# A change to a kernel

A Trainium2 kernel in Tile. Each change is traced through the code before it is run; then its result is given, and at the end why.

## The inputs

From the reference program:

~~~python
D_MODEL = 1024
BATCH = 1
SEQ = 512
DEPTH = 2
CTX_LEN = 256
GRID_W = 64
SSD_D_INNER = 2 * D_MODEL
SSD_HEADDIM = 64
SSD_HEADS = SSD_D_INNER // SSD_HEADDIM
SSD_GROUPS = 8
SSD_HPG = SSD_HEADS // SSD_GROUPS
SSD_STATE = 128
SSD_CONV = 5
SSD_CHUNK = 128
SSD_GN = SSD_GROUPS * SSD_STATE
XBC_WIDTH = SSD_D_INNER + 2 * SSD_GN
POOL_WIDTH = D_MODEL
POOL_WINDOWS = (2, 4, 8, 16)
POOL_GROUP = POOL_WIDTH // len(POOL_WINDOWS)
FFN_HIDDEN = -(-(8 * D_MODEL) // (3 * 256)) * 256
IN_COLS = SSD_D_INNER + XBC_WIDTH + 2 * SSD_HEADS + POOL_WIDTH + 2 * D_MODEL
IN_SPLITS = (SSD_D_INNER,
             SSD_D_INNER + XBC_WIDTH,
             SSD_D_INNER + XBC_WIDTH + 2 * SSD_HEADS,
             SSD_D_INNER + XBC_WIDTH + 2 * SSD_HEADS + POOL_WIDTH)
EPS = 1e-6
kernel_name = "hybrid_ssd_pool_dit_block"
_drawn_inputs = setup_inputs
def setup_inputs(seed: int = 0) -> dict:
    key = jax.random.key(seed)
    ks = jax.random.split(key, 24)
    f32 = jnp.float32
    def nrm(k, shape, scale):
        return jax.random.normal(k, shape, f32) * scale
    H = SSD_HEADS
    dt0 = jnp.exp(jax.random.uniform(ks[10], (DEPTH, 2, H), f32, minval=math.log(1e-3), maxval=math.log(1e-1)))
    return {
        "x": nrm(ks[0], (BATCH, SEQ, D_MODEL), 1.0),
        "c": nrm(ks[1], (BATCH, D_MODEL), 1.0),
        "ctx": nrm(ks[2], (BATCH, CTX_LEN, D_MODEL), 1.0),
        "c_ctx": nrm(ks[3], (D_MODEL,), 1.0),
        "w_ada": nrm(ks[4], (DEPTH, D_MODEL, 6 * D_MODEL), 0.5 * D_MODEL ** -0.5),
        "b_ada": nrm(ks[5], (DEPTH, 6 * D_MODEL), 0.02),
        "g_mix": 1.0 + nrm(ks[6], (DEPTH, D_MODEL), 0.05),
        "w_in": nrm(ks[7], (DEPTH, D_MODEL, IN_COLS), D_MODEL ** -0.5),
        "conv_w": nrm(ks[8], (DEPTH, SSD_CONV, XBC_WIDTH), SSD_CONV ** -0.5),
        "conv_b": nrm(ks[9], (DEPTH, XBC_WIDTH), 0.02),
        "dt_bias": dt0 + jnp.log(-jnp.expm1(-dt0)),
        "a_log": jnp.log(jax.random.uniform(ks[11], (DEPTH, 2, H), f32, minval=1.0, maxval=16.0)),
        "d_skip": 1.0 + nrm(ks[12], (DEPTH, 2, H), 0.05),
        "ssd_norm_w": 1.0 + nrm(ks[13], (DEPTH, SSD_D_INNER), 0.05),
        "w_ssd_out": nrm(ks[14], (DEPTH, SSD_D_INNER, D_MODEL), SSD_D_INNER ** -0.5),
        "pool_w": nrm(ks[15], (DEPTH, len(POOL_WINDOWS), POOL_GROUP, POOL_GROUP), POOL_GROUP ** -0.5),
        "pool_scale": 1.0 + nrm(ks[16], (DEPTH, POOL_WIDTH), 0.1),
        "w_pool_out": nrm(ks[17], (DEPTH, POOL_WIDTH, D_MODEL), POOL_WIDTH ** -0.5),
        "w_out": nrm(ks[18], (DEPTH, D_MODEL, D_MODEL), D_MODEL ** -0.5),
        "g_ffn": 1.0 + nrm(ks[19], (DEPTH, D_MODEL), 0.05),
        "w_gate_up": nrm(ks[20], (DEPTH, D_MODEL, 2 * FFN_HIDDEN), D_MODEL ** -0.5),
        "w_down": nrm(ks[21], (DEPTH, FFN_HIDDEN, D_MODEL), FFN_HIDDEN ** -0.5),
        "g_final": 1.0 + nrm(ks[22], (D_MODEL,), 0.05),
    }
def setup_inputs(seed=0):
    import zlib
    import numpy as np
    out = dict(_drawn_inputs(seed))
    spreads = {}
    factors = {'ctx': 8.0,
     'c_ctx': 6.357,
     'g_mix': 2.716,
     'conv_b': 8.0,
     'd_skip': 8.0,
     'ssd_norm_w': 4.934,
     'pool_scale': 2.696,
     'g_ffn': 2.734}
    for name, (base, spread) in spreads.items():
        noise = np.random.default_rng([zlib.crc32(name.encode()), seed]).standard_normal(out[name].shape)
        drawn = base * np.exp(spread * noise) if base else spread * noise
        out[name] = __import__('jax').numpy.asarray(drawn.astype(out[name].dtype))
    for name, factor in factors.items():
        out[name] = (out[name] * factor).astype(out[name].dtype)
    return out
~~~

## The kernel

This version passes the check below. Parts that the changes do not touch are left out, as marked.

~~~python
from contextlib import ExitStack
import numpy as np
import concourse.bass as bass
import concourse.tile as tile
from concourse import mybir
from concourse._compat import with_exitstack
F32 = mybir.dt.float32
F32R = mybir.dt.float32r
AF = mybir.ActivationFunctionType
ALU = mybir.AluOpType
PSUM = bass.MemoryType.PSUM
DRAM = bass.MemoryType.DRAM
P = 128
LAT, CTX = 512, 256
W = LAT + CTX
KT = 8
CO = 514
CW = CO + CTX
GROUPS = 8
EPS = 1e-6
HID = 2816
HT = HID // P
FPARTS = ((0, 8), (8, 8), (16, 6))
C_GMIX, C_GFFN, C_CW, C_CB, C_D0, C_D1 = 0, 8, 16, 176, 208, 224
C_SW, C_PS, C_BADA, C_DTB, C_ALOG, C_GFIN = 240, 256, 264, 312, 313, 377
NPK = 385
M_ID, M_LE, M_GE, M_GT, M_LT, M_ONE, M_MEAN, M_GMEAN = (i * P for i in range(8))
LOG1P = (0.999999999271439, -0.4999998172448636, 0.33332569182057536, -0.2498739275057332,
         0.19891537473050444, -0.16108631911400692, 0.12425102890284874, -0.0825353315392931,
         0.04155762209256862, -0.01344483078864869, 0.0020376904634758827)
SLOT = 2600.0
class _W:
    def __init__(self, k, src, n, lo):
        self.k, self.src, self.n, self.lo, self.t = k, src, n, lo, None
    def get(self):
        if self.t is None:
            self.t = self.k.load_w(self.src, self.n, self.lo)
        return self.t
class _K:
    def __init__(self, ctx, tc):
        self.tc, self.nc = tc, tc.nc
        self.uid = 0
        self.side, self.t = [], 0.0
        self.cst = ctx.enter_context(self.pool("cst", 1))
        self.wp = ctx.enter_context(self.pool("wp", 2))
        self.ps = ctx.enter_context(tc.tile_pool(name="ps", bufs=1, space=PSUM))
        self.dr = ctx.enter_context(tc.tile_pool(name="dr", bufs=1, space=DRAM))
    def pool(self, name, bufs, side="left"):
        return self.tc.tile_pool(name=name, bufs=bufs, side=side, reuse_waits="tile")
    def nm(self, s):
        self.uid += 1
        return f"{s}_{self.uid}"
    def tile(self, pool, tag, bufs, shape, dt=F32):
        return pool.tile(shape, dt, tag=tag, bufs=bufs, name=self.nm(tag))
    def psum(self, tag):
        return self.ps.tile([P, 512], F32, tag=tag, bufs={"pl": 2, "py": 2}.get(tag, 1), name=self.nm(tag))
    def dscr(self, name, shape):
        return self.dr.tile(shape, F32, tag=name, name=name)
    def load_w(self, src, n, lo_eng):
        nc = self.nc
        raw = self.tile(self.wp, "raw", 3, [P, 1024])
        nc.sync.dma_start(raw[:, :n], src)
        hi = self.tile(self.wp, "whi", 2, [P, 1024], F32R)
        lo = self.tile(self.wp, "wlo", 2, [P, 1024], F32R)
        with self.tc.high_priority():
            nc.scalar.copy(hi[:, :n], raw[:, :n])
            e = nc.vector if lo_eng == "V" else nc.gpsimd
            e.tensor_tensor(lo[:, :n], raw[:, :n], hi[:, :n].bitcast(F32), op=ALU.subtract)
        return hi, lo
    def W(self, src, n=1024, lo="V"):
        return _W(self, src, n, lo)
    def tick(self):
        self.t = 0.0
        for g in list(self.side):
            if next(g, StopIteration) is StopIteration:
                self.side.remove(g)
    def drain(self):
        while self.side:
            self.tick()
    def mm3(self, o, w, off, act, c0, c1, first, last, m=P):
        T = self.nc.tensor
        hi, lo = w.get()
        wh, wl = hi[:, off:off + m], lo[:, off:off + m]
        ah, al = act
        T.matmul(o, wh, ah[:, c0:c1], start=first, stop=False)
        T.matmul(o, wl, ah[:, c0:c1], start=False, stop=False)
        T.matmul(o, wh, al[:, c0:c1], start=False, stop=last)
        self.t += 3 * (c1 - c0) / 2.37
        if self.t >= SLOT:
            self.tick()
    def run(self, items, nxt=None):
        for i, it in enumerate(items):
            it["w"].get()
            n = items[i + 1]["w"] if i + 1 < len(items) else nxt
            if n is not None:
                n.get()
            acts, m = it["acts"], it.get("m", P)
            offs = it.get("offs") or [k * m for k in range(len(acts))]
            for c0, c1 in it["rg"]:
                if c0 >= LAT:
                    o = self.psum("pc")[:m, :c1 - c0]
                else:
                    o = self.psum("pl")[:m, :c1 - c0]
                for k, a in enumerate(acts):
                    self.mm3(o, it["w"], offs[k], a, c0, c1, k == 0, k == len(acts) - 1, m)
                it["ev"](o, c0, c1)
FULL = ((0, LAT), (LAT, W))
LATR = ((0, LAT),)
CTXR = ((LAT, W),)
HALVES = (((0, 256),), ((256, 512),))
@with_exitstack
def tile_hybrid_ssd_pool_dit(ctx, tc, xin, cond, wada, pk, win, wdt, wso, wpw, wpo, wo, wgu, wdn,
                             masks, rcount, out):
    nc = tc.nc
    V, A, G, T = nc.vector, nc.scalar, nc.gpsimd, nc.tensor
    K = _K(ctx, tc)
    ctx.enter_context(tc.manual_schedule(engines={mybir.EngineType.PE}))
    cst = K.cst
    mk = cst.tile([P, 8 * P], F32, name="mk")
    nc.sync.dma_start(mk[:], masks)
    ident = mk[:, M_ID:M_ID + P]
    epst = cst.tile([P, 1], F32, name="epst")
    V.memset(epst[:], EPS)
    cnd = cst.tile([P, KT, 2], F32, name="cnd")
    nc.sync.dma_start(cnd[:], cond)
    scnd = cst.tile([P, KT, 32], F32, name="scnd")
    V.memset(scnd[:], 0.0)
    A.activation(scnd[:, :, 0:2], cnd[:], AF.Silu)
    pks, mods, dsk, aneg = [], [], [], []
    for l in range(2):
        t = cst.tile([P, NPK], F32, name=f"pk{l}")
        nc.sync.dma_start(t[:], pk[l])
        pks.append(t)
        mods.append(cst.tile([P, 6, KT, 2], F32, name=f"mod{l}"))
        d = cst.tile([P, 16], F32, name=f"dsk{l}")
        G.tensor_tensor(d[:], t[:, C_D0:C_D0 + 16], t[:, C_D1:C_D1 + 16], op=ALU.add)
        dsk.append(d)
        a = cst.tile([P, 64], F32, name=f"aneg{l}")
        A.activation(a[:], t[:, C_ALOG:C_ALOG + 64], AF.Exp)
        G.tensor_scalar(a[:], a[:], -1.0, 0.0, op0=ALU.mult, op1=ALU.add)
        aneg.append(a)
    scaled = {1: C_GMIX, 4: C_GFFN}
    def adaln_section(l, s, pool, bufs):
        acc = K.psum("py")[:, :256]
        for k in range(KT):
            for hf in range(2):
                w = K.tile(pool, "wada", bufs, [P, 512])
                c0 = s * 1024 + hf * 512
                nc.sync.dma_start(w[:], wada[l, k * P:(k + 1) * P, c0:c0 + 512])
                for q in range(2):
                    j = 2 * hf + q
                    T.matmul(acc[32 * j:32 * j + 32, :], scnd[:, k, :], w[:, q * 256:(q + 1) * 256],
                             start=k == 0, stop=k == KT - 1, tile_position=(0, 32 * j), skip_group_check=True)
                yield
        row = K.tile(pool, "adarow", 1, [P, 256])
        V.tensor_copy(row[:], acc)
        yield
        tp = K.psum("py")
        for h in range(2):
            T.transpose(tp[:, h * P:(h + 1) * P], row[:, h * P:(h + 1) * P], ident)
        m = mods[l][:, s]
        b = pks[l][:, C_BADA + s * KT:C_BADA + (s + 1) * KT]
        for h in range(2):
            V.tensor_tensor(m[:, h::2, :],
                            tp[:, h * P:(h + 1) * P].rearrange("p (j c) -> p j c", c=32)[:, :, 0:2],
                            b[:, h::2].unsqueeze(2).to_broadcast([P, 4, 2]), op=ALU.add)
        if s in scaled:
            g = pks[l][:, scaled[s]:scaled[s] + KT].unsqueeze(2).to_broadcast([P, KT, 2])
            V.scalar_tensor_tensor(m, m, 1.0, g, op0=ALU.add, op1=ALU.mult)
        yield
    def adaln(secs, pool, bufs):
        for l, s in secs:
            yield from adaln_section(l, s, pool, bufs)
    class Rms:
        def __init__(self, pool, c0, c1, eng=V):
            self.pool, self.c0, self.c1, self.acc, self.eng = pool, c0, c1, None, eng
            self.r = None
        def add(self, t):
            c0, c1 = self.c0, self.c1
            q = K.tile(self.pool, "tmp", 4, [P, W])
            A.activation(q[:, c0:c1], t[:, c0:c1], AF.Square)
            if self.acc is None:
                self.acc = q
            else:
                self.eng.tensor_tensor(self.acc[:, c0:c1], self.acc[:, c0:c1], q[:, c0:c1], op=ALU.add)
        def fin(self, mask, early=False):
            c0, c1 = self.c0, self.c1
            r = K.tile(self.pool, "tmp", 4, [P, W])
            self.r = r
            for a in range(c0, c1, 512):
                b = min(c1, a + 512)
                o = K.psum("pcb")[:, :b - a]
                T.matmul(o, mk[:, mask:mask + P], self.acc[:, a:b], start=True, stop=True)
                ld = A.preload_act_table_set("natural_log_exp_and_others")
                tc.keep_in_program_order(ld)
                with tc.issue_after(ld.ins):
                    A.activation(r[:, a:b], o, AF.Ln, bias=epst[:])
                A.activation(r[:, a:b], r[:, a:b], AF.Exp, scale=-0.5)
                yield
    def norm_apply(rms, xt, acts, l, s, j):
        c0, c1 = rms.c0, rms.c1
        if rms.r is None:
            for _ in rms.fin(M_MEAN):
                pass
        r = rms.r
        for k in range(KT):
            t = K.tile(rms.pool, "tmp", 4, [P, W])
            hi, lo = acts[k]
            sh = mods[l][:, s, k, j:j + 1]
            V.scalar_tensor_tensor(t[:, c0:c1], xt[k][:, c0:c1], mods[l][:, s + 1, k, j:j + 1], r[:, c0:c1],
                                   op0=ALU.mult, op1=ALU.mult)
            A.activation(hi[:, c0:c1], t[:, c0:c1], AF.Identity, bias=sh)
            V.scalar_tensor_tensor(lo[:, c0:c1], t[:, c0:c1], sh, hi[:, c0:c1].bitcast(F32),
                                   op0=ALU.add, op1=ALU.subtract)
    def norm_gen(rms, *a):
        yield
        norm_apply(rms, *a)
    def pairs(pool, n=KT):
        return [(K.tile(pool, "h", 16, [P, W], F32R), K.tile(pool, "h", 16, [P, W], F32R)) for _ in range(n)]
    def split(t, hi, lo, n):
        A.copy(hi[:, :n], t[:, :n])
        V.tensor_tensor(lo[:, :n], t[:, :n], hi[:, :n].bitcast(F32), op=ALU.subtract)
    def pool_path(l, acts, cx, dp, first, nxt):
        n = W if cx else LAT
        rg = FULL if cx else LATR
        mdram, D = [], {}
        with K.pool(f"pp{l}", 2) as pp:
            if cx:
                K.side.append(adaln([(0, 2), (0, 4), (0, 3), (0, 5)], pp, 3))
            us = []
            for i in range(2):
                u = pp.tile([P, 912], F32, tag="pu", name=K.nm("pu"))
# ... lines 233 to 236 left out
                G.memset(u[:, 904:912], 0.0)
                us.append((u, ul))
            rcs, pms, qs, ths = {}, {}, {}, {}
            def u_item(i):
                gi = i // 2
                u, ul = us[i % 2]
                def ev(o, c0, c1):
                    if c0 == 0:
                        A.copy(ul[:, :, 8:72], o.rearrange("p (r w) -> p r w", w=64))
                    else:
                        A.copy(u[:, 648:904], o)
                    if c1 == n:
                        fin()
                def fin():
                    if gi not in rcs:
                        rcs[gi] = K.tile(pp, "rc", 2, [P, W])
                        nc.sync.dma_start(rcs[gi][:, :n], rcount[gi:gi + 1, :n].to_broadcast([P, n]))
                    rc = rcs[gi]
                    s = K.tile(pp, "sw", 2, [P, 912])
                    e = 912 if cx else 640
                    V.tensor_tensor(s[:, :e - 1], u[:, :e - 1], u[:, 1:e], op=ALU.add)
                    ln = e - 1
                    for st in range(1, gi + 1):
                        sh = 1 << st
                        ln -= sh
                        G.tensor_tensor(s[:, :ln], s[:, :ln], s[:, sh:sh + ln], op=ALU.add)
                    pm = K.tile(pp, "pm", 2, [P, W])
                    o = 8 - (1 << gi)
                    r3 = lambda t: t[:, :LAT].rearrange("p (r w) -> p r w", w=64)
                    V.tensor_tensor(r3(pm), s[:, :640].rearrange("p (r w) -> p r w", w=80)[:, :, o:o + 64], r3(rc),
                                    op=ALU.mult)
                    V.tensor_tensor(r3(pm), r3(pm), ul[:, :, 8:72], op=ALU.subtract)
                    if cx:
                        V.tensor_tensor(pm[:, LAT:], s[:, 640 + o:640 + o + CTX], rc[:, LAT:], op=ALU.mult)
                        V.tensor_tensor(pm[:, LAT:], pm[:, LAT:], u[:, 648:904], op=ALU.subtract)
                    pms[i] = (K.tile(pp, "pq", 20, [P, W], F32R), K.tile(pp, "pq", 20, [P, W], F32R))
                    split(pm, *pms[i], n)
                return dict(w=first if i == 0 and first else K.W(win[l, 48 + i]), acts=acts, rg=rg, ev=ev)
            pww = {}
            def pw_item(gi, ct):
# ... lines 277 to 281 left out
                def ev(o, c0, c1):
                    if c0 == 0:
                        qs[qi] = (K.tile(pp, "pq", 20, [P, W], F32R), K.tile(pp, "pq", 20, [P, W], F32R),
                                  K.tile(pp, "pm", 2, [P, W]))
                    hi, lo, t = qs[qi]
                    A.activation(t[:, c0:c1], o, AF.Copy, scale=pks[l][:, C_PS + qi:C_PS + qi + 1])
                    if c1 == n:
                        split(t, hi, lo, n)
                return dict(w=pww[r], acts=[pms[2 * gi], pms[2 * gi + 1]], offs=[base, base + P], rg=rg, ev=ev)
            def gp_item(c):
                def ev(o, c0, c1):
                    if c0 == 0:
                        ths[c] = K.tile(pp, "th", 3, [P, W])
                    A.activation(ths[c][:, c0:c1], o, AF.Tanh, scale=0.5)
                return dict(w=K.W(win[l, 64 + c]), acts=acts, rg=rg, ev=ev)
            def po_item(c):
                def ev(o, c0, c1):
                    th = ths[c]
                    V.scalar_tensor_tensor(th[:, c0:c1], th[:, c0:c1], 1.0, o, op0=ALU.add, op1=ALU.mult)
                    if c1 == n:
                        d = K.dscr(f"m{c}", [P, W])
                        nc.sync.dma_start(d[:, :n], th[:, :n])
                        mdram.append(d)
                return dict(w=K.W(wpo[l, c]), acts=[qs[k][:2] for k in range(KT)], rg=rg, ev=ev)
            def dt_item():
                def ev(o, c0, c1):
                    if c0 == 0:
                        D["tp"] = tc.tile_pool(name=f"dtmp{l}", bufs=1, reuse_waits="tile")
                        D["tpp"] = D["tp"].__enter__()
                        D["raw"] = D["tpp"].tile([64, W], F32, name=K.nm("dtraw"))
                    A.activation(D["raw"][:, c0:c1], o, AF.Identity, bias=pks[l][:64, C_DTB:C_DTB + 1])
                return dict(w=K.W(wdt[l], 512), acts=acts, m=64, rg=FULL, ev=ev)
            gp = [gp_item(c) for c in range(KT)]
            K.run([u_item(i) for i in range(8)] + [dt_item()], gp[0]["w"])
            K.side.append(dt_gen(l, D, dp))
            pw = lambda gi: [pw_item(gi, 0), pw_item(gi, 1)]
            K.run([gp[0]] + pw(0) + pw(1) + [gp[1]] + pw(2) + pw(3) + [gp[2]])
            po = [po_item(c) for c in range(KT)]
            seq = []
            for c in range(KT):
                seq.append(po[c])
                if c + 3 < KT:
                    seq.append(gp[c + 3])
            K.run(seq, nxt)
            K.drain()
            D["tp"].__exit__(None, None, None)
        return mdram, D
    def dt_gen(l, D, dp):
        tp = D["tpp"]
        raw = D["raw"]
        yield
        t = K.psum("ptr")
        for c in range(6):
            T.transpose(t[:, c * 64:(c + 1) * 64], raw[:, c * P:(c + 1) * P], ident[:64, :64])
        v = tp.tile([P, 384], F32, name=K.nm("dtv"))
        V.tensor_copy(v[:], t[:, :384])
        e = tp.tile([P, 384], F32, name=K.nm("dte"))
        V.tensor_scalar(e[:], v[:], -1.0, 0.0, op0=ALU.mult, op1=ALU.add)
        V.tensor_tensor(e[:], e[:], v[:], op=ALU.min)
        A.activation(e[:], e[:], AF.Exp)
        q = tp.tile([P, 384], F32, name=K.nm("dtq"))
        V.tensor_scalar(q[:], e[:], LOG1P[10], 0.0, op0=ALU.mult, op1=ALU.add)
        for k in range(9, -1, -1):
            V.scalar_tensor_tensor(q[:], q[:], LOG1P[k], e[:], op0=ALU.add, op1=ALU.mult)
        dt = dp.tile([P, 6, 64], F32, name=K.nm("dt"))
        V.scalar_tensor_tensor(dt[:].rearrange("p a b -> p (a b)"), v[:], 0.0, q[:], op0=ALU.max, op1=ALU.add)
        da = tp.tile([P, 2, 6, 32], F32, name=K.nm("da"))
        V.tensor_tensor(da[:].rearrange("p d c h -> p c d h"),
                        dt[:].rearrange("p c (d h) -> p c d h", d=2),
                        aneg[l][:].rearrange("p (d h) -> p d h", d=2).unsqueeze(1).to_broadcast([P, 6, 2, 32]),
                        op=ALU.mult)
        for _ in range(5):
            yield
        daf = da[:].rearrange("p d c h -> p (d c h)")
        cum = K.psum("ptr")
        T.matmul(cum[:, :192], mk[:, M_LE:M_LE + P], daf[:, :192], start=True, stop=True)
        T.matmul(cum[:, 192:384], mk[:, M_GE:M_GE + P], daf[:, 192:], start=True, stop=True)
        aj = dp.tile([P, 6, 64], F32, name=K.nm("aj"))
        A.copy(aj[:].rearrange("p c (d h) -> p c d h", d=2),
               cum[:, :384].rearrange("p (d c h) -> p c d h", d=2, c=6))
        tot = K.psum("pst")
        T.matmul(tot[:, :384], mk[:, M_ONE:M_ONE + P], daf, start=True, stop=True)
        dec = dp.tile([P, 2, 6, 32], F32, name=K.nm("dec"))
        A.activation(dec[:].rearrange("p d c h -> p (d c h)"), tot[:, :384], AF.Exp)
        suf = K.psum("pcb")
        T.matmul(suf[:, :192], mk[:, M_GT:M_GT + P], daf[:, :192], start=True, stop=True)
        T.matmul(suf[:, 192:384], mk[:, M_LT:M_LT + P], daf[:, 192:], start=True, stop=True)
        wend = dp.tile([P, 6, 64], F32, name=K.nm("wend"))
        A.activation(wend[:].rearrange("p c (d h) -> p c d h", d=2),
                     suf[:, :384].rearrange("p (d c h) -> p c d h", d=2, c=6), AF.Exp)
        V.tensor_tensor(wend[:], wend[:], dt[:], op=ALU.mult)
        yield
        yield
        arow = K.dscr("arow", [6, 64, P])
        erow = K.dscr("erow", [64, W])
        ar = tp.tile([64, W], F32, name=K.nm("ar"))
        er = raw
        t1, t2 = K.psum("ptr"), K.psum("pst")
        for c in range(6):
            o = t1[:64, c * P:(c + 1) * P] if c < 4 else t2[:64, (c - 4) * P:(c - 3) * P]
            T.transpose(o, aj[:, c, :], ident)
        V.tensor_copy(ar[:, :LAT], t1[:64, :])
        V.tensor_copy(ar[:, LAT:], t2[:64, :CTX])
        A.activation(er[:], ar[:], AF.Exp)
        nc.sync.dma_start(arow[:].rearrange("c r t -> r c t"), ar[:].rearrange("r (c t) -> r c t", t=P))
        nc.sync.dma_start(erow[:], er[:])
        D.update(dt=dt, aj=aj, dec=dec, wend=wend, arow=arow, erow=erow)
    def ssd_gen(l, g, cvs, z, D, pool, yndram):
        full = l == 0
        n = W if full else LAT
        x, B, C = (cvs["x0"], cvs["x1"]), cvs["B"], cvs["C"]
        h0 = 4 * g
        off = lambda c: P * c if c < 4 else CO + P * (c - 4)
        tok, cs, wts, dst = {}, {}, {}, {}
        order = (4, 5, 0, 1, 2, 3)
        eorder = order if full else order[2:]
        y = []
        bank = {}
        dirs = {3: (1,), 0: (0,)}
        def s1(c):
            o = off(c)
            tr = K.psum("ptr")
            for i, s in enumerate((x[0], x[1], B)):
                T.transpose(tr[:, i * P:(i + 1) * P], s[:, o:o + P], ident)
            f = full or c < 4
            if f:
                T.matmul(tr[:, 384:512], B[:, o:o + P], C[:, o:o + P], start=True, stop=True)
            e = 512 if f else 384
            tk = K.tile(pool, "tok", 6, [P, 512])
            A.copy(tk[:, :e], tr[:, :e])
            tok[c] = tk
            xw = K.tile(pool, "xw", 2, [P, 2, 4, 64])
            ds = dirs.get(c, (0, 1))
            d0, nd = ds[0], len(ds)
            G.tensor_tensor(xw[:, d0:d0 + nd],
                            tk[:, :256].rearrange("p (h q) -> p h q", h=4).unsqueeze(1).to_broadcast([P, nd, 4, 64]),
                            D["wend"][:, c, :].rearrange("p (d h) -> p d h", d=2)[:, d0:d0 + nd, h0:h0 + 4]
                            .unsqueeze(3).to_broadcast([P, nd, 4, 64]), op=ALU.mult)
            cs[c] = xw
        def step(d, dst_, src, c):
            t = K.tile(pool, "sct", 2, [P, 256])
            G.tensor_tensor(t[:].rearrange("p (h q) -> p h q", h=4),
                            cs[src][:, d, :].rearrange("p (h q) -> p h q", h=4),
                            D["dec"][:, d, c, h0:h0 + 4].unsqueeze(2).to_broadcast([P, 4, 64]), op=ALU.mult)
            V.tensor_tensor(cs[dst_][:, d, :], cs[dst_][:, d, :], t[:], op=ALU.add)
        def s2(c):
            ds = dirs.get(c, (0, 1))
            c0, c1 = ds[0] * 256, (ds[-1] + 1) * 256
            xw = cs[c]
            st = K.psum("pst")
            T.matmul(st[:, c0:c1], tok[c][:, 256:384], xw[:].rearrange("p d h q -> p (d h q)")[:, c0:c1],
                     start=True, stop=True)
            s_ = K.tile(pool, "cs", 6, [P, 2, 256])
            A.copy(s_[:].rearrange("p d q -> p (d q)")[:, c0:c1], st[:, c0:c1])
            cs[c] = s_
            if c == 5:
                step(0, 5, 4, 5)
                step(1, 4, 5, 4)
            elif c in (0, 1, 2):
                step(0, c, 5 if c == 0 else c - 1, c)
            elif c == 3:
                for b in (3, 2, 1):
                    step(1, b, 4 if b == 3 else b + 1, b)
        def cb(c):
            ab = K.tile(pool, "ab", 3, [P, 2, 4, P])
            for d in range(2):
                r0 = d * 32 + h0
                nc.sync.dma_start(ab[:, d], D["arow"][c:c + 1, r0:r0 + 4, :].to_broadcast([P, 4, P]))
            ajv = D["aj"][:, c, :].rearrange("p (d h) -> p d h", d=2)[:, :, h0:h0 + 4]
            G.tensor_tensor(ab[:], ab[:], ajv.unsqueeze(3).to_broadcast([P, 2, 4, P]), op=ALU.subtract)
            abf = ab[:].rearrange("p d h i -> p d (h i)")
            V.tensor_tensor(abf[:, 0], abf[:, 0], abf[:, 1], op=ALU.min)
            A.activation(abf[:, 0], abf[:, 0], AF.Exp)
            cm = K.tile(pool, "cbm", 2, [P, 2, P])
            G.tensor_tensor(cm[:], tok[c][:, 384:512].unsqueeze(1).to_broadcast([P, 2, P]),
                            mk[:, M_LE:M_LE + 2 * P].rearrange("p (a b) -> p a b", a=2), op=ALU.mult)
            wt = K.tile(pool, "wt", 3, [P, 4, P])
            for h in range(4):
                A.activation(wt[:, h], cm[:, 0], AF.Copy, scale=D["dt"][:, c, h0 + h:h0 + h + 1])
            for h in range(4):
                V.scalar_tensor_tensor(wt[:, h], cm[:, 1], D["dt"][:, c, 32 + h0 + h:33 + h0 + h],
                                       wt[:, h], op0=ALU.mult, op1=ALU.add)
            V.tensor_tensor(wt[:], wt[:], ab[:, 0], op=ALU.mult)
            wts[c] = wt
        def intra(c):
            if c == 4:
                bank["c"] = K.psum("py")
            if c == 0:
                bank[0], bank[1] = K.psum("py"), K.psum("py")
            for pr in range(2):
                o = (bank[pr][:, c * P:(c + 1) * P] if c < 4 else
                     bank["c"][:, pr * 256 + (c - 4) * P:pr * 256 + (c - 3) * P])
                for q in range(2):
                    h = 2 * pr + q
                    T.matmul(o[q * 64:(q + 1) * 64, :], tok[c][:, h * 64:(h + 1) * 64],
                             wts[c][:, h], start=True, stop=True, tile_position=(0, 64 * q), skip_group_check=True)
            if c in (3, 5):
                for pr in range(2):
                    if len(y) < 2:
                        y.append(K.tile(pool, "y", 2, [P, W]))
                    dd = dsk[l][:, 2 * g + pr:2 * g + pr + 1]
                    if c == 3:
                        V.scalar_tensor_tensor(y[pr][:, :LAT], x[pr][:, :LAT], dd, bank[pr][:],
                                               op0=ALU.mult, op1=ALU.add)
                    else:
                        V.scalar_tensor_tensor(y[pr][:, LAT:], x[pr][:, CO:CO + CTX], dd,
                                               bank["c"][:, pr * 256:(pr + 1) * 256], op0=ALU.mult, op1=ALU.add)
        sin = [{5: 4, 0: 5, 1: 0, 2: 1, 3: 2}, {4: 5, 3: 4, 2: 3, 1: 2, 0: 1}]
        def inter(pr, d):
            ea = K.tile(pool, "ea", 2, [P, W])
            for q in range(2):
                r = d * 32 + h0 + 2 * pr + q
                nc.sync.dma_start(ea[q * 64:(q + 1) * 64, :n], D["erow"][r:r + 1, :n].to_broadcast([64, n]))
            yb = K.psum("py")
            for c in range(4):
                T.matmul(yb[:, c * P:(c + 1) * P], cs[sin[d][c]][:, d, pr * P:(pr + 1) * P],
                         C[:, c * P:(c + 1) * P], start=True, stop=True)
            V.tensor_tensor(ea[:, :LAT], ea[:, :LAT], yb[:], op=ALU.mult)
            G.tensor_tensor(y[pr][:, :LAT], y[pr][:, :LAT], ea[:, :LAT], op=ALU.add)
            if full:
                c = 5 if d == 0 else 4
                yb = K.psum("pcb")
                T.matmul(yb[:, :P], cs[sin[d][c]][:, d, pr * P:(pr + 1) * P],
                         C[:, off(c):off(c) + P], start=True, stop=True)
                V.tensor_tensor(ea[:, c * P:(c + 1) * P], ea[:, c * P:(c + 1) * P], yb[:, :P], op=ALU.mult)
                G.tensor_tensor(y[pr][:, c * P:(c + 1) * P], y[pr][:, c * P:(c + 1) * P],
                                ea[:, c * P:(c + 1) * P], op=ALU.add)
        lag = 3
        nE = len(eorder)
        sh = 0 if full else 2
        for t in range(max(8, 1 + sh + nE + lag)):
            if t < 6:
                s1(order[t])
            if 2 <= t < 8:
                s2(order[t - 2])
            i = t - 1 - sh
            if 0 <= i < nE:
                cb(eorder[i])
            i -= lag
            if 0 <= i < nE:
                intra(eorder[i])
            yield
        for pr in range(2):
            for d in range(2):
                inter(pr, d)
                yield
        rms = Rms(pool, 0, n, G)
        while len(z) < 3:
            yield
        for pr in range(2):
            V.tensor_tensor(y[pr][:, :n], y[pr][:, :n], z[pr][:, :n], op=ALU.mult)
            rms.add(y[pr])
        yield
        yield
        yield from rms.fin(M_GMEAN)
        r = rms.r
        for pr in range(2):
            i = 2 * g + pr
            V.scalar_tensor_tensor(y[pr][:, :n], y[pr][:, :n], pks[l][:, C_SW + i:C_SW + i + 1], r[:, :n],
                                   op0=ALU.mult, op1=ALU.mult)
            hi, lo = K.tile(pool, "yr", 2, [P, W], F32R), K.tile(pool, "yr", 2, [P, W], F32R)
            split(y[pr], hi, lo, n)
            dh, dl = K.dscr(f"ynh{i}", [P, W]), K.dscr(f"ynl{i}", [P, W])
            nc.sync.dma_start(dh[:, :n], hi[:, :n].bitcast(F32))
            nc.sync.dma_start(dl[:, :n], lo[:, :n].bitcast(F32))
            yndram.append((dh, dl))
    def final_gen(rms, xt):
        yield
        for _ in rms.fin(M_MEAN):
            pass
        r = rms.r
        c0, c1 = rms.c0, rms.c1
        for k in range(KT):
            V.scalar_tensor_tensor(xt[k][:, c0:c1], xt[k][:, c0:c1], pks[1][:, C_GFIN + k:C_GFIN + k + 1],
                                   r[:, c0:c1], op0=ALU.mult, op1=ALU.mult)
            nc.sync.dma_start(out[k * P:(k + 1) * P, c0:c1], xt[k][:, c0:c1])
    xd = [K.dscr(f"xs{k}", [P, W]) for k in range(KT)]
    def x_tiles(pool):
        return [K.tile(pool, "x", 8, [P, W]) for _ in range(KT)]
    hpool = K.pool("h0", 16, "right")
    hp = hpool.__enter__()
    h1 = pairs(hp)
    with K.pool("s0", 2) as sp:
        xt = x_tiles(sp)
        rl, rc_ = Rms(sp, 0, LAT), Rms(sp, LAT, W)
        for k in range(KT):
            nc.sync.dma_start(xt[k][:], xin[k * P:(k + 1) * P, :])
        for r_ in (rl, rc_):
            for k in range(KT):
                r_.add(xt[k])
        for r_ in (rl, rc_):
            for _ in r_.fin(M_MEAN):
# ... lines 574 to 579 left out
    for l in range(2):
        cx = l == 0
        n = W if cx else LAT
        rg = FULL if cx else LATR
        with K.pool(f"dp{l}", 1) as dp:
# ... lines 585 to 587 left out
            with K.pool(f"sd{l}", 2) as sd:
                ups = []
                for i in range(2):
                    u = sd.tile([P, 774], F32, tag="up", bufs=2, name=K.nm("up"))
                    for c0 in (0, 514, 772):
                        G.memset(u[:, c0:c0 + 2], 0.0)
                    ups.append(u)
                cnt = [0]
                def conv_item(ci, key, out_, w=None, lo="V"):
                    r = FULL if (cx or key != "C") else LATR
                    def ev(o, c0, c1):
# ... lines 599 to 603 left out
                        if c1 != r[-1][1]:
                            return
                        e = CW if len(r) == 2 else LAT
                        t = K.tile(sd, "cv", 7, [P, CW])
                        cw = lambda i: pks[l][:, C_CW + i * 32 + ci:C_CW + i * 32 + ci + 1]
                        G.tensor_scalar(t[:, :e], u[:, 2:2 + e], cw(2), pks[l][:, C_CB + ci:C_CB + ci + 1],
                                        op0=ALU.mult, op1=ALU.add)
                        for i in (0, 1, 3, 4):
                            V.scalar_tensor_tensor(t[:, :e], u[:, i:i + e], cw(i), t[:, :e],
                                                   op0=ALU.mult, op1=ALU.add)
                        A.activation(t[:, :e], t[:, :e], AF.Silu)
                        out_[key] = t
                    return dict(w=w or K.W(win[l, 16 + ci], lo=lo), acts=h1, rg=r, ev=ev)
                def z_item(ci, zs):
                    def ev(o, c0, c1):
                        if c0 == 0:
                            zs.append(K.tile(sd, "z", 2, [P, W]))
                        A.activation(zs[-1][:, c0:c1], o, AF.Silu)
                        if c1 == n and len(zs) == 2:
                            zs.append(True)
                    return dict(w=K.W(win[l, ci], lo="G"), acts=h1, rg=rg, ev=ev)
                def gate_item(c):
                    st = {}
                    def ev(o, c0, c1):
                        if c0 == 0:
                            st["t"] = K.tile(sd, "tmp", 4, [P, W])
                        A.activation(st["t"][:, c0:c1], o, AF.Tanh, scale=0.5)
                        if c1 == n:
                            d = K.dscr(f"g{c}", [P, W])
                            nc.sync.dma_start(d[:, :n], st["t"][:, :n])
                            gdram.append(d)
                    return dict(w=K.W(win[l, 56 + c]), acts=h1, rg=rg, ev=ev)
                def a_items(g, o, w=None):
                    return [conv_item(16 + g, "B", o, w), conv_item(24 + g, "C", o, lo="G"),
                            conv_item(2 * g, "x0", o), conv_item(2 * g + 1, "x1", o, lo="G")]
# ... lines 639 to 642 left out
                for g in range(GROUPS):
                    o = {}
                    outs.append(o)
                    its.append((a_items(g + 1, o) if g + 1 < GROUPS else []) +
                               [z_item(2 * g + i, zs[g]) for i in range(2)] +
                               ([gate_item(c) for c in range(KT)] if g + 1 == GROUPS else []))
                wn = K.W(wso[l, 0, 0])
                for j, it in enumerate(its):
                    if j > 0:
                        K.side.append(ssd_gen(l, j - 1, outs[j - 1], zs[j - 1], D, sd, yndram))
                    K.run(it, its[j + 1][0]["w"] if j + 1 < len(its) else wn)
                K.drain()
        qpool = K.pool(f"q{l}", 16, "left" if l == 0 else "right")
        qp = qpool.__enter__()
        with K.pool(f"ff{l}", 2) as sp:
            def loadyn(pool, i0):
                r = pairs(pool)
                for c0, c1 in rg:
                    for i in range(8):
                        for j in range(2):
                            nc.sync.dma_start(r[i][j][:, c0:c1].bitcast(F32), yndram[i0 + i][j][:, c0:c1])
                return r
            p1 = {}
            yn0 = loadyn(hp, 0)
            yn1 = loadyn(qp, 8)
            def so0_item(c, w=None):
                def ev(o, c0, c1):
                    if c0 == 0:
                        p1[c] = K.tile(sp, "x", 8, [P, W])
                    A.copy(p1[c][:, c0:c1], o)
                return dict(w=w or K.W(wso[l, c, 0]), acts=yn0, rg=rg, ev=ev)
            merged = []
            def so1_item(c):
                def ev(o, c0, c1):
                    V.tensor_tensor(p1[c][:, c0:c1], p1[c][:, c0:c1], o, op=ALU.add)
                    if c1 < n:
                        return
                    th = K.tile(sp, "th", 2, [P, W])
                    nc.sync.dma_start(th[:, :n], gdram[c][:, :n])
                    m = K.tile(sp, "mt", 2, [P, W])
                    nc.sync.dma_start(m[:, :n], mdram[c][:, :n])
                    V.scalar_tensor_tensor(th[:, :n], th[:, :n], 1.0, p1[c][:, :n], op0=ALU.add, op1=ALU.mult)
                    G.tensor_tensor(th[:, :n], th[:, :n], m[:, :n], op=ALU.add)
# ... lines 686 to 692 left out
            def resid(c, s, o, c0, c1):
                j = 0 if c0 < LAT else 1
                V.scalar_tensor_tensor(xt[c][:, c0:c1], o, mods[l][:, s, c, j:j + 1], xt[c][:, c0:c1],
                                       op0=ALU.mult, op1=ALU.add)
            def wo_item(c, r, rms, w=None):
                def ev(o, c0, c1):
                    resid(c, 2, o, c0, c1)
                    rms.add(xt[c])
                return dict(w=w or K.W(wo[l, c], lo="V" if r is splits[0] else "G"), acts=merged, rg=r, ev=ev)
# ... lines 702 to 704 left out
            for k in range(KT):
                xt.append(K.tile(sp, "x", 8, [P, W]))
# ... lines 707 to 718 left out
            def gu_items(i, r, w=None, lo="V"):
                def ev_a(o, c0, c1):
                    if c0 == r[0][0]:
                        gus[i] = K.tile(sp, "th", 2, [P, W])
                    A.activation(gus[i][:, c0:c1], o, AF.Silu)
                def ev_b(o, c0, c1):
                    sa = gus[i]
                    if i not in act:
                        act[i] = pairs(hp, 1)[0]
                    hi, lo = act[i]
                    V.tensor_tensor(sa[:, c0:c1], sa[:, c0:c1], o, op=ALU.mult)
                    if c1 == r[-1][1]:
                        a, b = r[0][0], c1
                        A.copy(hi[:, a:b], sa[:, a:b])
                        V.tensor_tensor(lo[:, a:b], sa[:, a:b], hi[:, a:b].bitcast(F32), op=ALU.subtract)
                return [dict(w=w or K.W(wgu[l, i], lo=lo), acts=h2, rg=r, ev=ev_a),
                        dict(w=K.W(wgu[l, HT + i], lo=lo), acts=h2, rg=r, ev=ev_b)]
            def dn_item(p, c, r, rms):
                f0, fn = FPARTS[p]
                def ev(o, c0, c1):
                    resid(c, 5, o, c0, c1)
                    if rms:
                        rms.add(xt[c])
                return dict(w=K.W(wdn[l, c, :, f0 * P:(f0 + fn) * P], fn * P, "G" if r is splits[1] else "V"),
                            acts=[act[k] for k in range(f0, f0 + fn)], rg=r, ev=ev)
# ... lines 744 to 774 left out
_ORDER = ["xin", "cond", "wada", "pk", "win", "wdt", "wso", "wpw", "wpo", "wo", "wgu", "wdn", "masks", "rcount"]
def _tiles(w):
    k, n = w.shape
    return np.ascontiguousarray(w.reshape(k // P, P, n // P, P).transpose(2, 1, 0, 3).reshape(n // P, P, k))
def _pc(v):
    return v.reshape(-1, P).T
def _pack(i):
# ... lines 782 to 816 left out
    for gi, kk in enumerate((2, 4, 8, 16)):
        for c0, reps, ln in ((0, 8, 64), (LAT, 1, CTX)):
            t = np.arange(ln)
            cnt = np.clip(t + kk // 2, 0, ln) - np.clip(t - kk // 2, 0, ln)
            rc[gi, c0:c0 + reps * ln] = np.tile(1.0 / cnt, reps)
    f["rcount"] = rc
    return {k: np.ascontiguousarray(v) for k, v in f.items()}
def kernel(**inputs):
# ... lines 825 to 829 left out
    for name in _ORDER:
        a = packed[name]
        arrays[f"in_{name}"] = a
        args.append(nc.dram_tensor(f"in_{name}", a.shape, mybir.dt.from_np(a.dtype), kind="ExternalInput").ap())
    args.append(nc.dram_tensor("out_0", (1024, LAT), F32, kind="ExternalOutput").ap())
# ... lines 835 to 840 left out
~~~

## The check

Each version is built for the chip and then run in the instruction-level simulator with its race detector on. The run must end, and the outputs must be finite and agree with the reference within bounds. A version can fail by a data race, a semaphore race, a deadlock, NaN or inf, wrong values, a read of memory that it has not written, or a refusal by the build. The simulator fills memory that was never written with NaN and refuses most reads of bytes that still belong to an earlier tile. Tile gives a tile its slot at its first write; tiles of one tag take their slots in the order in which the code first writes them, while other ready work may be reordered; a deadlock over slots is found when the kernel is built. The race detector takes semaphore waits and drains, with what follows from them, as order. Queue order serves between TensorE's matmuls and transposes, except in the row-tile case below; on another engine it does not order a compute instruction's write after an earlier compute instruction's read, whatever the distance. It also counts as data races, when nothing orders them, two engines on one PSUM bank and 32-partition quadrant, reads included; two matmuls from different row tiles of one tiling mode into one bank and quadrant; and two Pool instructions in which different Q7 cores both read or both write the same 16 partitions, the cores being counted from each operand's start partition. A wait on an engine's compute instruction covers its earlier compute instructions. Most reads of SBUF or PSUM bytes last written under another tensor's name are refused, padding included.

## Change 1, to the kernel above

~~~diff
--- before.py
+++ after.py
@@ -53,7 +53,7 @@
     def tile(self, pool, tag, bufs, shape, dt=F32):
         return pool.tile(shape, dt, tag=tag, bufs=bufs, name=self.nm(tag))
     def psum(self, tag):
-        return self.ps.tile([P, 512], F32, tag=tag, bufs={"pl": 2, "py": 2}.get(tag, 1), name=self.nm(tag))
+        return self.ps.tile([P, 512], F32, tag=tag, bufs={"pl": 2, "py": 2, "ptr": 2}.get(tag, 1), name=self.nm(tag))
     def dscr(self, name, shape):
         return self.dr.tile(shape, F32, tag=name, name=name)
     def load_w(self, src, n, lo_eng):
@@ -189,12 +189,9 @@
             self.r = r
             for a in range(c0, c1, 512):
                 b = min(c1, a + 512)
-                o = K.psum("pcb")[:, :b - a]
+                o = K.psum("pst")[:, :b - a]
                 T.matmul(o, mk[:, mask:mask + P], self.acc[:, a:b], start=True, stop=True)
-                ld = A.preload_act_table_set("natural_log_exp_and_others")
-                tc.keep_in_program_order(ld)
-                with tc.issue_after(ld.ins):
-                    A.activation(r[:, a:b], o, AF.Ln, bias=epst[:])
+                A.activation(r[:, a:b], o, AF.Ln, bias=epst[:])
                 A.activation(r[:, a:b], r[:, a:b], AF.Exp, scale=-0.5)
                 yield
     def norm_apply(rms, xt, acts, l, s, j):
@@ -363,7 +360,7 @@
         T.matmul(tot[:, :384], mk[:, M_ONE:M_ONE + P], daf, start=True, stop=True)
         dec = dp.tile([P, 2, 6, 32], F32, name=K.nm("dec"))
         A.activation(dec[:].rearrange("p d c h -> p (d c h)"), tot[:, :384], AF.Exp)
-        suf = K.psum("pcb")
+        suf = K.psum("ptr")
         T.matmul(suf[:, :192], mk[:, M_GT:M_GT + P], daf[:, :192], start=True, stop=True)
         T.matmul(suf[:, 192:384], mk[:, M_LT:M_LT + P], daf[:, 192:], start=True, stop=True)
         wend = dp.tile([P, 6, 64], F32, name=K.nm("wend"))
@@ -394,9 +391,9 @@
         off = lambda c: P * c if c < 4 else CO + P * (c - 4)
         tok, cs, wts, dst = {}, {}, {}, {}
         order = (4, 5, 0, 1, 2, 3)
-        eorder = order if full else order[2:]
+        eorder = (0, 1, 2, 3, 4, 5) if full else (0, 1, 2, 3)
         y = []
-        bank = {}
+        bank, eas = {}, {}
         dirs = {3: (1,), 0: (0,)}
         def s1(c):
             o = off(c)
@@ -455,7 +452,7 @@
             cm = K.tile(pool, "cbm", 2, [P, 2, P])
             G.tensor_tensor(cm[:], tok[c][:, 384:512].unsqueeze(1).to_broadcast([P, 2, P]),
                             mk[:, M_LE:M_LE + 2 * P].rearrange("p (a b) -> p a b", a=2), op=ALU.mult)
-            wt = K.tile(pool, "wt", 3, [P, 4, P])
+            wt = K.tile(pool, "wt", 4, [P, 4, P])
             for h in range(4):
                 A.activation(wt[:, h], cm[:, 0], AF.Copy, scale=D["dt"][:, c, h0 + h:h0 + h + 1])
             for h in range(4):
@@ -488,10 +485,16 @@
                                                bank["c"][:, pr * 256:(pr + 1) * 256], op0=ALU.mult, op1=ALU.add)
         sin = [{5: 4, 0: 5, 1: 0, 2: 1, 3: 2}, {4: 5, 3: 4, 2: 3, 1: 2, 0: 1}]
         def inter(pr, d):
-            ea = K.tile(pool, "ea", 2, [P, W])
+            ea = K.tile(pool, "ea", 2, [P, LAT])
+            if full:
+                ec = K.tile(pool, "ec", 4, [P, P])
             for q in range(2):
                 r = d * 32 + h0 + 2 * pr + q
-                nc.sync.dma_start(ea[q * 64:(q + 1) * 64, :n], D["erow"][r:r + 1, :n].to_broadcast([64, n]))
+                nc.sync.dma_start(ea[q * 64:(q + 1) * 64, :LAT], D["erow"][r:r + 1, :LAT].to_broadcast([64, LAT]))
+                if full:
+                    c = 5 if d == 0 else 4
+                    nc.sync.dma_start(ec[q * 64:(q + 1) * 64, :],
+                                      D["erow"][r:r + 1, c * P:(c + 1) * P].to_broadcast([64, P]))
             yb = K.psum("py")
             for c in range(4):
                 T.matmul(yb[:, c * P:(c + 1) * P], cs[sin[d][c]][:, d, pr * P:(pr + 1) * P],
@@ -499,32 +502,38 @@
             V.tensor_tensor(ea[:, :LAT], ea[:, :LAT], yb[:], op=ALU.mult)
             G.tensor_tensor(y[pr][:, :LAT], y[pr][:, :LAT], ea[:, :LAT], op=ALU.add)
             if full:
+                eas[pr, d] = ec
+        def inter_ctx():
+            yb = K.psum("py")
+            for i, (pr, d) in enumerate(eas):
                 c = 5 if d == 0 else 4
-                yb = K.psum("pcb")
-                T.matmul(yb[:, :P], cs[sin[d][c]][:, d, pr * P:(pr + 1) * P],
+                T.matmul(yb[:, i * P:(i + 1) * P], cs[sin[d][c]][:, d, pr * P:(pr + 1) * P],
                          C[:, off(c):off(c) + P], start=True, stop=True)
-                V.tensor_tensor(ea[:, c * P:(c + 1) * P], ea[:, c * P:(c + 1) * P], yb[:, :P], op=ALU.mult)
-                G.tensor_tensor(y[pr][:, c * P:(c + 1) * P], y[pr][:, c * P:(c + 1) * P],
-                                ea[:, c * P:(c + 1) * P], op=ALU.add)
-        lag = 3
-        nE = len(eorder)
-        sh = 0 if full else 2
-        for t in range(max(8, 1 + sh + nE + lag)):
-            if t < 6:
-                s1(order[t])
-            if 2 <= t < 8:
-                s2(order[t - 2])
-            i = t - 1 - sh
-            if 0 <= i < nE:
-                cb(eorder[i])
-            i -= lag
-            if 0 <= i < nE:
-                intra(eorder[i])
-            yield
+            for i, (pr, d) in enumerate(eas):
+                c = 5 if d == 0 else 4
+                ea = eas[pr, d]
+                V.tensor_tensor(ea[:, :P], ea[:, :P], yb[:, i * P:(i + 1) * P], op=ALU.mult)
+                G.tensor_tensor(y[pr][:, c * P:(c + 1) * P], y[pr][:, c * P:(c + 1) * P], ea[:, :P], op=ALU.add)
+        at = {}
+        for i, c in enumerate(order):
+            at.setdefault(i, []).append((s1, (c,)))
+            at.setdefault(i + 3, []).append((s2, (c,)))
+        t0 = 3
+        for i, c in enumerate(eorder):
+            t = t0 + i + (1 if c > 3 else 0)
+            at.setdefault(t, []).append((cb, (c,)))
+            at.setdefault(t + 4, []).append((intra, (c,)))
+        t = t0 + 4 + (9 if full else 5)
         for pr in range(2):
             for d in range(2):
-                inter(pr, d)
-                yield
+                at.setdefault(t, []).append((inter, (pr, d)))
+                t += 1
+        if full:
+            at.setdefault(t, []).append((inter_ctx, ()))
+        for i in range(t + 1):
+            for f, a in at.get(i, ()):
+                f(*a)
+            yield
         rms = Rms(pool, 0, n, G)
         while len(z) < 3:
             yield
~~~

### Trace

1. The diff in order.
   - `psum`: tag `ptr` goes from 1 to 2 banks.
   - `Rms.fin`: bank tag `pcb` becomes `pst`. The table preload, its program-order pin and its `issue_after` go.
   - `dt_gen`: `suf` moves from `pcb` to `ptr`.
   - `eorder` becomes 0,1,2,3(,4,5), and a dict `eas` appears.
   - `wt` goes from 3 to 4 slots.
   - `inter`: `ea` shrinks to [P, 512]. A new tag `ec` has 4 slots of [P, 128], filled from `erow`.
   - `inter_ctx`: four context matmuls in one `py` bank, then V multiplies and G adds.
   - The stage loop becomes the table `at`, with new lags.

2. PSUM count. Before: pl 2, pc 1, py 2, ptr 1, pst 1, pcb 1 = 8 banks. After, every printed `pcb` user is gone (`fin`, `suf`, `inter`), so pl 2, pc 1, py 2, ptr 2, pst 1 = 8. That fills the 8 banks per partition. An unprinted `pcb` use cannot be excluded or assumed.

3. SBUF during `sd0`, in bytes per partition, padded to 32.
   - `cst`: mk 4096, epst 32, cnd 64, scnd 1024, pk 2×1568, mod 768, dsk 128, aneg 512 = 9760.
   - `wp`: 7×4096 = 28672. `h`: 16×3072 = 49152. `dp`: 4×1536 = 6144.
   - `sd`: up 6208, cv 7×3104 = 21728, z 6144, tmp 12288, tok 12288, xw 4096, sct 2048, cs 12288, ab 12288, cbm 2048, wt 8192, y 6144, yr 6144, ea 4096, ec 2048 = 118048.
   - Total 211776, against about 212,800. It fits by about 1,000 bytes. Growth is +2048 (wt) +2048 (ec) −2048 (ea).

4. The removed preload. Was it an ordering that data relied on? It read and wrote no tensor. Ln still reads `o`, and Exp still reads and writes `r`, both tracked. The Trainium skill's page on ScalarE activation LUTs says the compiler back end puts a load before every activation that needs one, so only table-switch time is at risk.

5. The table for layer 0. `s1` runs at t=0..5 for c=4,5,0,1,2,3, and `s2` at t=3..8. `cb`: c=0..3 at 3..6, c=4 at 3+4+1=8, c=5 at 9. `intra`: 7,8,9,10,12,13. `inter`: t=3+4+9=16..19. `inter_ctx`: 20. Does each consumer follow its producer? `tok[0]` is made at t=2 and used by `cb(0)` at 3; `tok[3]` is made at 5 and used at 6. `s2(3)` at 8 precedes the inters. Layer 1: `intra` 7..10, `inter` 12..15, no context part.

6. `xw` has 2 slots and the s1→s2 lag is now 3. The third `xw` (c=0, t=2) needs the slot read by `s2(4)` at t=3. Is that a cycle? PE is in program order, but no PE instruction between them reads the third `xw`; `s1(0)`'s transposes feed `tk` through A. `s2(4)` reads only `tok[4]` and the first `xw`. The G write simply waits. The fourth frees at `s2(5)`, t=4, and is needed at t=6.

7. `wt`, 4 slots: `cb(0..3)` fill them by t=6. The fifth, at t=8, needs `intra(0)` at t=7. The sixth, at 9, needs `intra(1)` at 8. No cycle. `ab` and `cbm` are consumed inside `cb`.

8. `py`, 2 banks: `bank[0]`, `bank[1]` live t=7..10. `bank["c"]` lives 12..13. Each inter takes one and V drains it. `inter_ctx` uses one. Could an adaln accumulator hold one here? Printed adaln is drained in `pool_path`, and the old `intra` held two `py` banks across PE work too, so a third holder would already have blocked it.

9. Overlap of consecutive generators. One layer-0 group has six items of 24 products over 768 columns; `tick` fires after 2916 or 3240. By hand the items give 2,3,2,3,2,3 = 15 ticks. The new generator runs ticks 0..20, then y·z at 21, `fin` at 23 and 24, and its end at 25. So the next one starts around old tick 15, and the old one steps first in each tick.

10. `cs`, 6 slots, across that overlap. New `s2(4)` is at old 18, after `inter(1,0)`; new `s2(5)` is at old 19, after `inter(1,1)`. `s2(5)`'s `pst` matmul waits for the A copy of the new `cs[4]`, which needs a free slot. Old `cs[4]` and `cs[5]` are held until `inter_ctx` at 20. Does PE block before that? Old `cs[0]` is last read at `inter(1,0)` (18), and `cs[1..3]` by 19, all earlier in PE order; slots come from a free pool. New `s2(0)`, at old 20, follows `inter_ctx`. Had an offset of 14 occurred, `cs[0]` at 18 still serves `s2(5)`. Closed, though this is the tightest place. Layer 1 starts the next after about 12 ticks: its first `s2` is at old 15, after the last inter.

11. `cv`, 7 slots. C of the old group is now held to tick 20. Next-but-one B and C bring the count to 7. Its x0 is written after item 3, about old tick 22, when C is free. x1, about new tick 10, needs B of the group before, last read by `s1` at new tick 5. Closed.

12. `y`, 2 slots: new y is first written at `intra(3)`, new t=10 = old 25, where the old generator has just emitted its last uses. One tick earlier would also be safe, since old work past 24 contains no PE instruction. `z` is read at 21 and rewritten near 25. `tok` is free after 13.

13. `pst` shared by `fin` and `s2`: the old `fin` at 23 precedes new `s2(3)`, and each is drained by A. `acc` depends only on earlier PE work. In `dt_gen`, `cum` and `suf` take the two `ptr` banks, and `t1` takes one freed by A.

14. Values. `eas` keys keep insertion order (0,0),(0,1),(1,0),(1,1), so both loops use the same i. d=0 reads `cs[4][:,0]` for c=5 and d=1 reads `cs[5][:,1]` for c=4; the steps at c=5 change only `cs[5][:,0]` and `cs[4][:,1]`. `ec` holds `erow` columns c*P..(c+1)*P of the same r, both 64-partition halves, before V reads it. `y` is first allocated at c=3, its right part is written at c=5 (t=13), and G adds to it at t=20.

15. Hardware rules. The four context matmuls use all rows, disjoint columns and `start=True` with no accumulation; the PSUM page says only the written-bits are cleared, not data, so earlier columns survive. V takes one PSUM input. G touches SBUF only.

16. Lines left out in `conv_item`, `pw_item`, `so1_item`, `pool_path`, `_pack` and `kernel` decide none of this. No fault was found. The riskiest access is the new `cs` copy during overlap, closed by `inter(1,0)` and `inter(1,1)` standing before it in PE order; the next risk is the space margin of about 1,000 bytes. The forecast is a pass.

Verdict before the run: it passes the check (chance of passing: 82 in 100).

### Result

The version deadlocked.

~~~text
DeadlockException: Deadlock detected!
Tile h_1413_8811 (needed by I-8827, InstDMACopy from kernel.py::672) is waiting for a slot of tag 'h' of pool 'h0' (bufs=16); all of that tag's slots are held by h_10_113, h_11_114, h_12_115, h_13_116, h_14_117, h_15_118, h_16_119, h_1_104, h_2_105, h_3_106, h_4_107, h_5_108, h_6_109, h_7_110, h_8_111, h_9_112.
Tile ec_1372_8492 (needed by I-8494, InstDMACopy from kernel.py::496) is waiting for a slot of tag 'ec' of pool 'sd0' (bufs=4); all of that tag's slots are held by ec_1256_7797, ec_1268_7857, ec_1274_7894, ec_1287_7962.
Tile z_1261_7818 (needed by I-7819, InstActivation from kernel.py::630) is waiting for a slot of tag 'z' of pool 'sd0' (bufs=2); all of that tag's slots are held by z_1239_7658, z_1246_7728.
Tile whi_1300_8023 (needed by I-8025, InstTensorCopy from kernel.py::66) is waiting for a slot of tag 'whi' of pool 'wp' (bufs=2); all of that tag's slots are held by whi_1249_7758, whi_1264_7848.
Tile raw_1360_8388 (needed by I-8389, InstDMACopy from kernel.py::62) is waiting for a slot of tag 'raw' of pool 'wp' (bufs=3); all of that tag's slots are held by raw_1299_8021, raw_1323_8161, raw_1348_8301.
Tile xw_1280_7917 (needed by I-7918, InstTensorTensor from kernel.py::413) is waiting for a slot of tag 'xw' of pool 'sd0' (bufs=2); all of that tag's slots are held by xw_1260_7816, xw_1272_7876.
Tile pc_1285_7945 (needed by I-7946, InstMatmult from kernel.py::85) is waiting for a slot of tag 'pc' of pool 'ps' (bufs=1); all of that tag's slots are held by pc_1262_7820.
Tile ea_1380_8544 (needed by I-8546, InstDMACopy from kernel.py::493) is waiting for a slot of tag 'ea' of pool 'sd0' (bufs=2); all of that tag's slots are held by ea_1286_7961, ea_1371_8491.
Tile ab_1345_8271 (needed by I-8272, InstDMACopy from kernel.py::446) is waiting for a slot of tag 'ab' of pool 'sd0' (bufs=3); all of that tag's slots are held by ab_1310_8066, ab_1318_8113, ab_1339_8221.
[cut]
~~~

## Trying a fix

In the printed part (the end is cut), `z_1261` waits for `z_1239` and `z_1246`, the group 6 pair. For `g == 7`, `a_items` is empty, so group 7's `z_item`s directly follow group 6's. The evacuation of `pc_1262` writes `z_1261`; the next z item's `pc_1285` matmul waits for that bank. In PE order, the fourth `inter` (`ea_1286`, `ec_1287`) and `inter_ctx` stand behind `pc_1285`, yet `y*z`, which frees the z slots, needs them. The new `t0`, lags and `t` set this off: `inter` moved from ticks 10..13 to 16..19 and `y*z` from 15 to 21. The repair tried is to separate the z pairs; a third z slot costs 3072 bytes against about 1,000 free, while the eight gate items need no z. Layer 1 shares these lines.

~~~diff
--- before.py
+++ after.py
@@ -654,6 +654,6 @@
                     outs.append(o)
                     its.append((a_items(g + 1, o) if g + 1 < GROUPS else []) +
-                               [z_item(2 * g + i, zs[g]) for i in range(2)] +
-                               ([gate_item(c) for c in range(KT)] if g + 1 == GROUPS else []))
+                               ([gate_item(c) for c in range(KT)] if g + 1 == GROUPS else []) +
+                               [z_item(2 * g + i, zs[g]) for i in range(2)])
                 wn = K.W(wso[l, 0, 0])
                 for j, it in enumerate(its):
~~~

Eight gates put roughly 20 ticks in layer 0 and 13 in layer 1 before the last z pair, while group 6 needs only about six more to reach `y*z`. Group 7's generator waits at `len(z) < 3`, then drains. Gates now share the four `tmp` slots with group 6's `Rms`, which holds at most three and needs only earlier PE work; gate slots free by DMA. Space and `gdram` order stay. A fault in unreached layer 1 remains possible but less likely. Chance of passing: 82 in 100.

The patched version passed the check.

The run bears out the cause and that parting the two z pairs is enough for these sizes; the patched version was not run on a chip. It cures the fault and keeps every line of the change. It gives up an overlap in layer 0: by the tick count, group 7's `y*z` and `fin` were issued among the gate items in the unpatched order. Now `len(z)` reaches 3 only at the last eviction of `K.run`, so both are issued in `K.drain()`, where `split` already fell.

## Why change 1 failed

A slot's release must not depend on an in-order PE instruction that stands behind one waiting, through an eviction, for that slot. The rule comes from the finite slots and from PE keeping written order. Before the change, the last `inter` came at step 13 of the generator, and the 15 ticks of `its[7]` had already issued it when the last group began. The patched order restores such a lead.

On a chip. The build stops while the instructions are being ordered, so no program exists and nothing reaches a chip.

The trace in hindsight. Step 12 is wrong: "`z` is read at 21 and rewritten near 25". It takes the middle groups, where four `a_items` come before the z items, as the rule for every group.

Step 9's count of 15 ticks per six items was right and gave the needed number, but the last trip of the loop was never run. Placing the z items first, with `pc` at one bank and `z` at two slots, would have shown PE stopping at the second item's context matmul after 19 steps.

Step 10 compared generators with each other and not with the main stream's evictions. Step 16 then named the `cs` copy as the riskiest access, while the longer hold on `z` was. The patched version passed with the `cs` order left as it was.

To carry over. When a change lengthens a generator stepped by ticks of an in-order PE stream, recount for every item group, and above all for one that lacks the items that open the others, whether each PE instruction that a shared slot's release needs is issued before the main stream blocks on that slot.
